# A change to a kernel

A Trainium2 kernel in raw Bass. Each change is traced through the code before it is run; then its result is given, and at the end why.

## The inputs

From the reference program:

~~~python
D_MODEL = 1024
BATCH = 1
SEQ = 512
DEPTH = 2
N_GROUPS = 4
GROUP_WIDTH = D_MODEL // N_GROUPS
D_MIX = N_GROUPS * GROUP_WIDTH
HEAD_DIM = 64
N_HEADS_G = GROUP_WIDTH // HEAD_DIM
RWKV_LORA = 32
RWKV_DECAY_SCALE = math.exp(-0.5)
RWKV_LNX_EPS = 64e-5
RWKV_IN = 3 * GROUP_WIDTH + 2 * RWKV_LORA
RWKV_COLS = RWKV_IN + GROUP_WIDTH
BRANCH_COLS = 4 * GROUP_WIDTH
W_IN_COLS = RWKV_COLS + 3 * BRANCH_COLS
CONV_WIDTH = 3
MOBA_BLOCK = 256
MOBA_TOPK = 3
MOBA_QBLOCK = 128
RET_CHUNK = 128
REL_BUCKETS = 32
REL_MAX_DIST = 128
NORM_EPS = 1e-6
kernel_name = "hymba_style_rwkv7_conv_moba_retnet_hybrid"
_drawn_inputs = setup_inputs
def setup_inputs(seed: int = 0) -> dict:
    key = jax.random.key(seed)
    ks = jax.random.split(key, 17)
    f32 = jnp.float32
    nrm = lambda k, shape: jax.random.normal(k, shape, f32)
    G, L = GROUP_WIDTH, RWKV_LORA
    return {
        "x": nrm(ks[0], (BATCH, SEQ, D_MODEL)),
        "norm_w": 1.0 + 0.02 * nrm(ks[1], (DEPTH, D_MODEL)),
        "w_in": nrm(ks[2], (DEPTH, D_MODEL, W_IN_COLS)) * D_MODEL ** -0.5,
        "w_out": nrm(ks[3], (DEPTH, D_MIX, D_MODEL)) * D_MIX ** -0.5,
        "rwkv_mu": jax.random.uniform(ks[4], (DEPTH, RWKV_IN), f32),
        "rwkv_w0": 0.5 * nrm(ks[5], (DEPTH, G)),
        "rwkv_w2": nrm(ks[6], (DEPTH, L, G)) * 0.5 * L ** -0.5,
        "rwkv_a0": 0.5 * nrm(ks[7], (DEPTH, G)),
        "rwkv_a2": nrm(ks[8], (DEPTH, L, G)) * 0.5 * L ** -0.5,
        "rwkv_k_k": 0.85 + 0.05 * nrm(ks[9], (DEPTH, G)),
        "rwkv_k_a": 1.0 + 0.05 * nrm(ks[10], (DEPTH, G)),
        "rwkv_r_k": 0.1 * nrm(ks[11], (DEPTH, N_HEADS_G, HEAD_DIM)),
        "rwkv_lnx_w": 1.0 + 0.02 * nrm(ks[12], (DEPTH, G)),
        "rwkv_lnx_b": 0.02 * nrm(ks[13], (DEPTH, G)),
        "conv_w": nrm(ks[14], (DEPTH, CONV_WIDTH, G)) * CONV_WIDTH ** -0.5,
        "rel_bias": 0.5 * nrm(ks[15], (REL_BUCKETS, N_HEADS_G)),
        "final_norm_w": 1.0 + 0.02 * nrm(ks[16], (D_MODEL,)),
    }
def setup_inputs(seed=0):
    import zlib
    import numpy as np
    out = dict(_drawn_inputs(seed))
    spreads = {}
    factors = {'rwkv_k_k': 8.0,
     'rwkv_lnx_w': 6.953,
     'rwkv_lnx_b': 6.882,
     'final_norm_w': 8.165,
     'rel_bias': 3.522}
    for name, (base, spread) in spreads.items():
        noise = np.random.default_rng([zlib.crc32(name.encode()), seed]).standard_normal(out[name].shape)
        drawn = base * np.exp(spread * noise) if base else spread * noise
        out[name] = __import__('jax').numpy.asarray(drawn.astype(out[name].dtype))
    for name, factor in factors.items():
        out[name] = (out[name] * factor).astype(out[name].dtype)
    return out
~~~

## The kernel

This version passes the check below. Parts that the changes do not touch are left out, as marked.

~~~python
import math
from contextlib import ExitStack
import numpy as np
import concourse.bass as bass
from concourse import mybir
F32 = mybir.dt.float32
F32R = mybir.dt.float32r
I32 = mybir.dt.int32
U8 = mybir.dt.uint8
ALU = mybir.AluOpType
ACT = mybir.ActivationFunctionType
AX_X = mybir.AxisListType.X
P = 128
DEPTH = 2
T = 512
D = 1024
G = 256
HEADS = 4
N = 64
NT = T // P
KT = D // P
CH = 64
# ... lines 23 to 25 left out
BUCKETS = 32
DECAY = math.exp(-0.5)
NORM_EPS = 1e-6
LNX_EPS = 64e-5
MASKED = -1e30
LEVELS = [1, 2, 4, 8, 16, 32]
RAW, HI, LO = 3, 3, 2
DIST = T + P
# ... lines 34 to 40 left out
TILES = ["k0", "k1", "wa", "r0", "r1", "v0", "v1", "rwkv_g0", "rwkv_g1",
         "rq0", "rq1", "rk0", "rk1", "rv0", "rv1", "ret_g0", "ret_g1",
         "mq0", "mq1", "mk0", "mk1", "mv0", "mv1", "moba_g0", "moba_g1",
# ... lines 44 to 56 stand in the diff
    COL[_n] = (_at, _at + _w)
    _at += _w
N_CONST = _at
# ... lines 60 to 69 left out
    for kind, job in [("copy", j) for j in ("mq0", "mq1", "mk0", "mk1", "mv0", "mv1")] + [(("gate", "moba", 0), 0), (("gate", "moba", 1), 0)] \
# ... lines 71 to 85 left out
    after = {1: [("chunk_g",)], 2: [("chunk_h",)], 3: [("chunk_q",), ("chain", 1)], 4: [("chunk_y1",), ("chain", 2)], 5: [("chain", 3)],
             6: [("chain", 4)], 7: [("chain", 5)], 8: [("chain", 6)], 9: [("chunk_y",)], 10: [("ln_mean",)], 11: [("ln_square",)],
             12: [("ln_var",)], 13: [("ln_recip", 0)], 14: [("ln_recip", 1)], 15: [("ln_scale",)], 16: [("rwkv_finish",)], 17: []}
# ... lines 89 to 98 left out
def project_name(step):
    kind = step[0]
    if kind == "gate":
        return f"{step[1]}_g{step[2]}"
    if kind in ("conv_c", "conv_h", "conv_b"):
        return {"conv_c": "cc", "conv_h": "ch", "conv_b": "cb"}[kind] + str(step[1])
    return step[1]
# ... lines 106 to 113 stand in the diff
        if name not in projections:
            layer.append((name, len(projections) % 2, readers))
            projections.append(name)
    turn = [0]
    def any6(name, readers=1, banks=(2, 3, 4, 5, 6, 7)):
        layer.append((name, banks[turn[0] % len(banks)], readers))
# ... lines 120 to 126 stand in the diff
        elif kind == "shift":
            proj(step[1], 2)
        elif kind == "copy":
# ... lines 130 to 192 left out
        elif kind == "ret_stat":
            layer += [("ret_ms0", 2, 1), ("ret_ms1", 3, 1)]
        elif kind == "project_out":
# ... lines 196 to 206 stand in the diff
    for part, names in (("pro", pro), ("layer", per_layer), ("epi", epi)):
# ... lines 208 to 224 left out
    with ExitStack() as ctx:
# ... lines 226 to 228 left out
        XY = sb("x_or_y", [P, KT, T])
        act_hi = sb("act_hi", [P, KT, T], F32R)
        act_lo = sb("act_lo", [P, KT, T], F32R)
# ... lines 232 to 234 left out
        PG = 1040
        pages = sb("pages", [P, 25 * PG])
        cst = sb("constants", [P, N_CONST])
        lmask = sb("level_mask", [P, 2, len(LEVELS), CH], U8)
        bias = sb("bias", [P, HEADS, T])
        par = sb("params", [P, DEPTH, N_PAR])
        der = sb("params_derived", [P, DEPTH, N_DER])
        lora_w = sb("lora_w", [2 * LORA, DEPTH, G])
        small = sb("small", [P, 32])
        w_end = sb("chunk_decay", [P, 2, NCH])
        def page(i, n=1):
            return pages[:, i * PG:(i + n - 1) * PG + 1024]
        def pair(i):
            return page(i).rearrange("p (a t) -> p a t", a=2)
        def half(i, j):
            return pages[:, i * PG + 512 * j:i * PG + 512 * (j + 1)]
        def const(name):
            a, b = COL[name]
            return cst[:, a:b]
        ident, head_mean, all_mean = const("ident"), const("head_mean"), const("all_mean")
        R, K, V, TH, TA, KN, PI = (pair(i) for i in (0, 1, 2, 3, 4, 5, 7))
        Pd = pages[:, 6 * PG:7 * PG].rearrange("p (a c t) -> p a c t", a=2, c=NCH)
        AR = pages[:, 8 * PG:8 * PG + 2048].rearrange("p (x a t) -> p x a t", x=2, a=2)
        WA = page(10)[:, 0:T]
        KF = pair(24)
        RRAW, MVRAW = pair(24), pair(10)
        BA = pages[:, 11 * PG:11 * PG + 2048].rearrange("p (m x i) -> p m x i", m=MATS, x=2)
        rows = {n: page(i).rearrange("p (t c) -> p t c", t=NT)
                for n, i in (("bet", 13), ("kap", 14), ("v", 15), ("mv", 2), ("rv", 23))}
        SC = pages[:, 16 * PG:16 * PG + MATS * 320].rearrange("p (m c) -> p m c", m=MATS)
        MQ, MK = pair(4), pair(7)
# ... lines 266 to 271 stand in the diff
        Y1 = pair(24)
        CU = pages[:, 23 * PG:24 * PG].rearrange("p (a t) -> p a t", a=2)
# ... lines 274 to 276 left out
        def s(name):
            if name not in sem:
                sem[name] = ctx.enter_context(nc.semaphore(name))
            return sem[name]
# ... lines 281 to 290 left out
        def at(name, layer, n=None):
            return s(name), layer * SIGNALS[name] + (SIGNALS[name] if n is None else n)
        def full(job, layer):
            b, nf, _, _ = locate(job, layer)
            return bank_full[b], nf + 1
        def read(job, layer, n=None):
            b, _, nr, readers = locate(job, layer)
            return bank_read[b], nr + (readers if n is None else n)
        def ps(job, layer):
            return bank[locate(job, layer)[0]]
        def done(job, layer):
            return bank_read[locate(job, layer)[0]]
        def unit(u):
            h, blk = divmod(u, NT)
            return h, h // 2, slice(64 * (h % 2), 64 * (h % 2) + 64), blk
        block = ctx.enter_context(nc.Block())
        @block.sync
# ... lines 308 to 316 stand in the diff
                if i >= RAW:
                    sp.wait_ge(s("w_split"), i - RAW + 1)
                if j < len(TILES):
                    c = TILE_COLS[TILES[j]]
                    src = w_in[layer, :, c:c + P]
# ... lines 322 to 358 stand in the diff
                    j = i - layer * n_stream
                    if j == len(TILES) + 4:
                        for k, m in enumerate(Y_ORDER):
# ... lines 362 to 367 stand in the diff
                    for k in range(RAW):
                        load_weights(i)
                        i += 1
                    for m in range(KT):
# ... lines 372 to 388 stand in the diff
                    pool.wait_ge(*full(STREAM[before[1]], before[0]))
                for a in range(2):
                    k = slice(a * H, (a + 1) * H)
                    raw = w_raw[:, i % RAW, k, :]
                    pool.tensor_tensor(w_hi[:, i % HI, k, :], raw, const("one").unsqueeze(2).to_broadcast([P, H, P]), ALU.mult).then_inc(s("w_high"), 1)
# ... lines 394 to 402 left out
        def _(pe):
            mm = pe.matmul
            def begin(job, layer):
                b, nf, nr, _ = locate(job, layer)
                if nr > 0:
                    pe.wait_ge(bank_read[b], nr)
                return bank[b]
# ... lines 410 to 443 stand in the diff
                    i = layer * len(STREAM) + STREAM.index(job)
# ... lines 445 to 449 left out
                    if job in ("k0", "out0"):
                        pe.wait_ge(*at("y_split" if is_out else "h_split", layer, n + 1))
# ... lines 452 to 458 left out
                def first_half(job):
                    begun.add(job)
                    for n in range(KT // 2):
                        product(job, n)
# ... lines 463 to 468 stand in the diff
                        product("k1", n)
                def shift(job):
                    if job not in ("k0", "k1"):
                        project(job)
                def copy(job):
                    project(job)
                def gate(group, p):
                    project(f"{group}_g{p}")
                def conv_c(p):
                    project(f"cc{p}")
                def conv_h(p):
                    project(f"ch{p}")
# ... lines 481 to 486 stand in the diff
                        end(mm(b[:, :], head_mean, KN[:, p, :], start=True, stop=True), f"kk{p}", layer)
                def lora():
                    pe.wait_ge(*at("lora_in", layer))
# ... lines 490 to 493 left out
                def bonus():
                    for p in range(2):
                        pe.wait_ge(*at("rkv", layer, p + 1))
                        b = begin(f"bonus{p}", layer)
                        end(mm(b[:, :], head_mean, R[:, p, :], start=True, stop=True), f"bonus{p}", layer)
                def to_rows(what):
                    src = {"v": V, "kap": PI, "bet": TA, "alp": AR[:, 0], "mv": MVRAW, "rv": MVRAW}[what]
                    for p in range(2):
# ... lines 502 to 505 left out
                        else:
                            pe.wait_ge(*at({"kap": "kappa", "bet": "beta", "alp": "alpha"}[what], layer))
# ... lines 508 to 694 left out
                def ln_var():
                    for p in range(2):
                        pe.wait_ge(*at("ln_sq", layer, p + 1))
                        b = begin(f"var{p}", layer)
                        end(mm(b[:, :], head_mean, LNS[:, p, :], start=True, stop=True), f"var{p}", layer)
                def ret_stat():
                    for p in range(2):
                        pe.wait_ge(*at("ret_sq", layer, p + 1))
                        b = begin(f"ret_ms{p}", layer)
# ... lines 704 to 714 stand in the diff
                           chain=chain, chunk_y=chunk_y, retain=retain,
                           ln_mean=ln_mean, ln_var=ln_var, ret_stat=ret_stat, project_out=project_out)
# ... lines 717 to 767 stand in the diff
                def shift(job):
                    act.wait_ge(*full(job, layer))
                    dst = {"k": K, "r": R, "v": V}[job[0]][:, int(job[1]), :] if job != "wa" else WA
# ... lines 771 to 776 stand in the diff
                    for p in range(2):
                        act.wait_ge(*read(f"k{p}", layer))
                        go(KN[:, p, :], K[:, p, :], ACT.Square, scale=par[:, layer, KKP + p:KKP + p + 1]).then_inc(s("kk_sq"), 1)
                def kk_norm():
                    for p in range(2):
                        act.wait_ge(*full(f"kk{p}", layer))
                        go(KN[:, p, :], ps(f"kk{p}", layer)[:, :], ACT.Sqrt, scale=64.0).then_inc(done(f"kk{p}", layer), 1)
                def lora_tanh():
                    act.wait_ge(*read("wa", layer))
                    go(WA[0:LORA], WA[0:LORA], ACT.Tanh).then_inc(s("lora_in"), 1)
# ... lines 787 to 792 left out
                def decay_exp():
                    for p in range(2):
                        act.wait_ge(*at("decay_sum", layer, p + 1))
                        src = TH[:, p, :].rearrange("p (c t) -> p c t", t=CH)
                        go(Pd[:, p, :, 1:CH + 1], src, ACT.Exp, scale=-0.5 * DECAY).then_inc(s("decay_exp"), 1)
                        go(PI[:, p, :], TH[:, p, :], ACT.Exp, scale=0.5 * DECAY).then_inc(s("decay_exp"), 1)
                def gate(group, p):
# ... lines 800 to 804 left out
                def copy(job):
                    act.wait_ge(*full(job, layer))
                    p = int(job[2])
                    if job == "rq0":
                        act.wait_ge(*at("kappa", layer))
                    if job[:2] == "rk":
                        act.wait_ge(*at("rotated", layer, 1 + p))
# ... lines 812 to 818 left out
                    go(dst, ps(job, layer)[:, :], ACT.Copy).then_inc(done(job, layer), 1)
                def to_rows(what):
                    for p in range(2):
                        job = f"rows_{what}{p}"
                        act.wait_ge(*full(job, layer))
                        src = ps(job, layer)[:, :]
# ... lines 825 to 829 left out
                        else:
                            if what == "rv" and p == 0 and layer == 0:
                                act.wait_ge(s("bias_out"), 16)
                            if what == "mv":
# ... lines 834 to 839 stand in the diff
                        ins = go(TiT[:, 8 * m:8 * m + 8, :], const("eye64").unsqueeze(1).to_broadcast([P, 8, CH]), ACT.Copy)
# ... lines 841 to 848 left out
                def attend(g):
                    if 1 <= g <= 16:
                        w = ((g - 1) % NT + 1) * P
                        act.wait_ge(*full(f"pt{g - 1}", layer))
                        go(PT[:, g % 2, 0:w], ps(f"pt{g - 1}", layer)[:, 0:w], ACT.Copy).then_inc(done(f"pt{g - 1}", layer), 1)
                    if g <= 15:
                        pb = PB[:, g % 2, 0:(g % NT + 1) * P]
                        act.wait_ge(*at("logit_max", layer, g + 1))
                        go(pb, pb, ACT.Exp, bias=small[:, g % 2:g % 2 + 1], accum_out=small[:, 2 + g % 2:3 + g % 2]).then_inc(s("prob"), 1)
                def conv_c(p):
# ... lines 859 to 861 left out
                    go(CU[:, p, 2:T + 2], ps(f"cc{p}", layer)[:, :], ACT.Copy).then_inc(done(f"cc{p}", layer), 1)
# ... lines 863 to 886 left out
                            go(RSB[:, u % 2, P:w], ps(f"rs{u}", layer)[:, P:w], ACT.Copy, scale=const("k_decay")[:, u:u + 1])\
# ... lines 888 to 899 left out
                        go(LNS[:, p, :], ps(f"var{p}", layer)[:, :], ACT.Sqrt, bias=const("eps")[:, 1:2]).then_inc(done(f"var{p}", layer), 1)
                def ret_root():
                    for p in range(2):
                        act.wait_ge(*read(f"ret_ms{p}", layer))
                        go(RSQ[:, p, :], RSQ[:, p, :], ACT.Sqrt).then_inc(s("ret_root"), 1)
                def split_y(k):
# ... lines 906 to 909 left out
                    else:
                        act.wait_ge(*at({0: "y_rwkv", 1: "y_conv", 3: "y_ret"}[k // 2], layer, k % 2 + 1))
                    go(act_hi[:, k, :], XY[:, k, :], ACT.Copy).then_inc(s("y_hi"), 1)
                def project_out(m):
                    square_x(layer, m)
                run = dict(norm=norm, shift=shift, kk_square=kk_square, kk_norm=kk_norm, lora_tanh=lora_tanh, lora=lora,
# ... lines 916 to 923 left out
        def _(dve):
            tt, ts, stt = dve.tensor_tensor, dve.tensor_scalar, dve.scalar_tensor_tensor
            n_step = [0]
            def mark(ins):
                n_step[0] += 1
                ins.then_inc(s("dve_step"), 1)
# ... lines 930 to 970 stand in the diff
                def shift(job):
# ... lines 972 to 978 left out
                def kk_norm():
# ... lines 980 to 983 left out
                    for p in range(2):
                        stt(KN[:, p, :], K[:, p, :], par[:, layer, KKP + p:KKP + p + 1], KN[:, p, :], ALU.mult, ALU.mult).then_inc(s("kk_unit"), 1)
                def decay_scan():
# ... lines 987 to 989 left out
                    for p in range(2):
                        dve.tensor_tensor_scan(TH[:, p, :], const("chunk_reset"), TH[:, p, :], 0.0, ALU.mult, ALU.add).then_inc(s("decay_sum"), 1)
# ... lines 992 to 1019 left out
                def gate(group, p):
# ... lines 1021 to 1029 left out
                            tt(SC[:, t * HEADS + 2 * p + hh, :], ps(job, layer)[:, 0:320], const("score_mask"), ALU.mult).then_inc(done(job, layer), 1)
# ... lines 1031 to 1034 left out
                    link(dve.tensor_copy(Ti, const("eye64").unsqueeze(1).to_broadcast([P, MATS, CH])))
# ... lines 1036 to 1082 left out
                def conv_c(p):
# ... lines 1084 to 1086 left out
                def conv_h(p):
# ... lines 1088 to 1110 left out
                            ins = tt(par8(GT, c)[:, p], chunk_ps(f"g{c}")[:, p], const("eye64").unsqueeze(1).to_broadcast([P, NT, N]), ALU.add)
# ... lines 1112 to 1144 left out
                        stt(RSB[:, u % 2, 0:P], ps(f"rs{u}", layer)[:, 0:P], const("k_decay")[:, u:u + 1], const("causal"), ALU.mult, ALU.mult)\
# ... lines 1146 to 1177 left out
                def split_y(k):
                    dve.wait_ge(*at("y_hi", layer, Y_ORDER.index(k) + 1))
                    tt(act_lo[:, k, :], XY[:, k, :], act_hi[:, k, :].bitcast(F32), ALU.subtract).then_inc(s("y_split"), 1)
                def project_out(m):
# ... lines 1182 to 1187 stand in the diff
                           conv_out=conv_out, chunk_g=chunk_g, chunk_h=chunk_h, chunk_q=chunk_q, chain=chain, chunk_y=chunk_y,
                           retain=retain, ln_mean=ln_mean, ret_stat=ret_stat, ret_recip=ret_recip, ret_finish=ret_finish,
                           ln_recip=ln_recip, ln_scale=ln_scale, rwkv_finish=rwkv_finish, split_y=split_y,
                           project_out=project_out, decay_exp=pads)
                for name, *args in STEPS:
                    if name in run:
                        run[name](*args)
def shape_constants():
    c = {}
# ... lines 1197 to 1203 stand in the diff
    rot[i[0::2], i[1::2]] = 1.0
    c["rot"] = rot
    c["causal"] = i[:, None] <= i[None, :]
    a, b = np.arange(P)[:, None] % CH, np.arange(CH)[None, :]
    c["score_mask"] = np.concatenate([a < b, a <= b, a < b, a <= b, b < a], axis=1)
    c["eye64"] = a == b
    gamma = 1.0 - 2.0 ** (-5.0 - np.arange(HEADS))
    pos = np.arange(T)
    c["k_decay"] = np.stack([gamma[h] ** -(kb * P + i.astype(np.float64)) * N ** -0.5 for h in range(HEADS) for kb in range(NT)], axis=1)
    c["eps"] = np.tile([[NORM_EPS, LNX_EPS]], (P, 1))
    c["chunk_reset"] = np.tile(pos % CH != 0, (P, 1))
    theta = (1.0 / (10000.0 ** np.linspace(0.0, 1.0, N // 2, dtype=np.float32))).astype(np.float32)
    angle = (pos.astype(np.float32)[None, :] * theta[:, None]).astype(np.float32).astype(np.float64)
    angle = angle[(i % N) // 2]
    c["cos"], c["sin"] = np.cos(angle), np.sin(angle)
    c["ret_eps"] = np.concatenate([NORM_EPS * gamma[2 * p + i[:, None] // N] ** (-2.0 * pos[None, :]) for p in range(2)], axis=1)
    consts = np.concatenate([np.asarray(c[n], np.float32) for n, _ in CONSTS], axis=1)
# ... lines 1221 to 1236 stand in the diff
    import numpy as _np
# ... lines 1238 to 1241 left out
    def give(name, a):
        a = _np.ascontiguousarray(a)
        arrays[f"in_{name}_dram"] = a
# ... lines 1245 to 1251 stand in the diff
    args.append(nc.dram_tensor("out_0_dram", (1, T, D), F32, kind="ExternalOutput").ap())
# ... lines 1253 to 1255 left out
~~~

## The check

Each version is built for the chip and then run in the instruction-level simulator with its race detector on. The run must end, and the outputs must be finite and agree with the reference within bounds. A version can fail by a data race, a semaphore race, a deadlock, NaN or inf, wrong values, a read of memory that it has not written, or a refusal by the build. The simulator fills memory that was never written with NaN and refuses most reads of bytes that still belong to an earlier tile.

## Change 1, to the kernel above

~~~diff
--- before.py
+++ after.py
@@ -44,13 +44,13 @@
          "cc0", "cc1", "ch0", "ch1", "cb0", "cb1", "conv_g0", "conv_g1"]
 OUT_TILES = [f"out{m}" for m in range(KT)]
 STREAM = TILES + OUT_TILES
-MU, W0, A0, KKP, KAP, RKP, LNW, LNB, CONVW, NORMW, FNORM = 0, 7, 9, 11, 13, 15, 17, 19, 21, 27, 35
-N_PAR = 43
+MU, W0, A0, KKP, KAP, RKP, LNW, LNB, CONVW, NORMW = 0, 7, 9, 11, 13, 15, 17, 19, 21, 27
+N_ROWS, N_PAR = 27, 35
 MU_ROW = {"r0": 0, "r1": 1, "k0": 2, "k1": 3, "v0": 4, "v1": 5, "wa": 6}
 MUC, HW0, HA0, KA2, KA1 = 0, 7, 9, 11, 13
 N_DER = 15
-CONSTS = [("ident", 128), ("head_mean", 128), ("all_mean", 128), ("one", 1), ("rot", 128), ("causal", 128),
-          ("score_mask", 320), ("eye64", 64), ("k_decay", 16), ("eps", 2),
+CONSTS = [("ident", 128), ("eps", 2), ("one", 1), ("head_mean", 128), ("all_mean", 1), ("rot", 128), ("causal", 128),
+          ("score_mask", 320), ("eye64", 64), ("k_decay", 16),
           ("chunk_reset", 512), ("cos", 512), ("sin", 512), ("ret_eps", 1024)]
 COL, _at = {}, 0
 for _n, _w in CONSTS:
@@ -106,8 +106,7 @@
 Y_ORDER = [6, 7, 4, 5, 0, 1, 2, 3]
 STEPS = layer_steps()
 def bank_jobs():
-    pro = [("params0", 6, 1), ("params1", 7, 1), *((f"bias_row{h}{j}", 4 + j, 1) for h in range(HEADS) for j in range(2))]
-    pro += [(f"x_in{m}", (3, 4, 5, 6, 7)[m % 5], 1) for m in range(KT)] + [("stat", 2, 1)]
+    pro = [("norm_cols", 7, 1)] + [(f"x_in{m}", m, 1) for m in range(KT)] + [("params0", 3, 1), ("params1", 4, 1)]
     layer = []
     projections = []
     def proj(name, readers):
@@ -120,7 +119,9 @@
         turn[0] += 1
     for step in STEPS:
         kind = step[0]
-        if kind == "k_pair":
+        if kind == "norm":
+            layer.append(("rn", 2, 0))
+        elif kind == "k_pair":
             proj("k0", 2), proj("k1", 2)
         elif kind == "first_half":
             proj(step[1], 2 if "_g" in step[1] else 1)
@@ -196,11 +197,11 @@
             proj(f"out{step[1]}", 1)
             if step[1] == KT - 1:
                 layer.append(("stat", 2, 1))
-    epi = [(f"row{t}{half}", 3 + (2 * t + half) % 5, 1) for t in range(NT) for half in range(2)]
+    epi = [(f"row{m}", 3 + m % 5, 1) for m in range(KT)]
     return pro, layer, epi
 def trunk_kernel(nc, x, norm_w, w_in, w_out, rwkv_mu, rwkv_w0, rwkv_w2, rwkv_a0, rwkv_a2, rwkv_k_k,
                  rwkv_k_a, rwkv_r_k, rwkv_lnx_w, rwkv_lnx_b, conv_w, rel_bias, final_norm_w,
-                 consts, level_masks, bucket_onehot, x_scratch, bias_scratch, out):
+                 consts, level_masks, x_scratch, bias_scratch, out):
     pro, per_layer, epi = bank_jobs()
     place = {}
     full_count, read_count = [0] * 8, [0] * 8
@@ -266,6 +267,13 @@
         Ti, TiT, Xm = (page(i).rearrange("p (m c) -> p m c", m=MATS) for i in (3, 5, 6))
         RQ, RK = pair(21), pair(22)
         bias_rows = pages[:, 21 * PG:21 * PG + HEADS * DIST].rearrange("p (h c) -> p h c", h=HEADS)
+        bias_table = pages[:, 21 * PG + HEADS * DIST:21 * PG + HEADS * DIST + BUCKETS * HEADS].rearrange("p (b h) -> p b h", h=HEADS)
+        out_rows = pages[:, 17 * PG:(17 + NT) * PG].rearrange("p (t c) -> p t c", c=PG)
+        norm_rows = page(10)[0:DEPTH * KT, 0:P]
+        par_rows = page(24)[0:N_ROWS, 0:DEPTH * P].rearrange("r (l c) -> r l c", l=DEPTH)
+        mask_words = page(11)[:, 0:2 * len(LEVELS) * CH].bitcast(I32)
+        fnorm = page(2)
+        mean_sq, root, rms = small[:, 8:12], small[:, 12:16], small[:, 16:20]
         UW = pages[:, 21 * PG:21 * PG + 2048].rearrange("p (m x i) -> p m x i", m=MATS, x=2)
         GT, HP, ST = (page(i).rearrange("p (a c i) -> p a c i", a=2, c=NCH) for i in (5, 3, 6))
         RSB, PB, PT = pair(1), pair(1), pair(10)
@@ -308,9 +316,9 @@
         def _(sp):
             def load(dst, src, name):
                 sp.dma_start(dst, src).then_inc(s(name), 16)
-            load(cst[:, 0:COL["rot"][0]], consts[:, 0:COL["rot"][0]], "const_a")
-            for t in range(NT):
-                load(page(17 + t), x[0, t * P:(t + 1) * P, :], f"x_loaded{t}")
+            a0, a1 = COL["ident"][0], COL["one"][1]
+            load(cst[:, a0:a1], consts[:, a0:a1], "const_a")
+            load(norm_rows, norm_w.rearrange("l (k c) -> (l k) c", c=P), "norm_loaded")
             n_stream = len(STREAM)
             def load_weights(i):
                 layer, j = divmod(i, n_stream)
@@ -322,37 +330,38 @@
                 else:
                     src = w_out[layer, :, (j - len(TILES)) * P:(j - len(TILES) + 1) * P]
                 sp.dma_start(w_raw[:, i % RAW, :, :], src.rearrange("(k p) c -> p k c", p=P)).then_inc(s(f"w_loaded{i % RAW}"), 16)
-            prow = page(13)[0:N_PAR, 0:DEPTH * P].rearrange("r (l c) -> r l c", l=DEPTH)
+            def load_x(t):
+                load(page(17 + t), x[0, t * P:(t + 1) * P, :], f"x_loaded{t}")
+            load_x(0)
             load_weights(0)
+            load_x(1)
+            load_weights(1)
+            load_x(2)
+            load_x(3)
             sp.wait_ge(s("par_clear"), 1)
             rws = lambda a, n: a.rearrange("l (r c) -> r l c", c=P)[0:n]
-            load(prow[0:6], rws(rwkv_mu[:, 0:768], 6), "par_loaded")
-            load(prow[6:7, :, 0:64], rwkv_mu[:, 768:832].rearrange("l (r c) -> r l c", r=1), "par_loaded")
+            load(par_rows[0:6], rws(rwkv_mu[:, 0:768], 6), "par_loaded")
+            load(par_rows[6:7, :, 0:64], rwkv_mu[:, 768:832].rearrange("l (r c) -> r l c", r=1), "par_loaded")
             for r0, a in ((W0, rwkv_w0), (A0, rwkv_a0), (KKP, rwkv_k_k), (KAP, rwkv_k_a), (LNW, rwkv_lnx_w), (LNB, rwkv_lnx_b)):
-                load(prow[r0:r0 + 2], rws(a, 2), "par_loaded")
-            load(prow[RKP:RKP + 2], rwkv_r_k.rearrange("l (r h) n -> r l (h n)", r=2), "par_loaded")
-            load(prow[CONVW:CONVW + 6], conv_w.rearrange("l j (p c) -> (j p) l c", p=2), "par_loaded")
-            load(prow[NORMW:NORMW + 8], rws(norm_w, 8), "par_loaded")
-            for l in range(DEPTH):
-                load(prow[FNORM:FNORM + 8, l, :], final_norm_w.rearrange("(r c) -> r c", c=P), "par_loaded")
-            load(page(14)[0:BUCKETS, 0:HEADS], rel_bias, "bias_in")
-            load(page(14)[BUCKETS:BUCKETS + 1, 0:HEADS], bucket_onehot[BUCKETS:BUCKETS + 1, DIST:DIST + HEADS], "bias_in")
-            load(page(15)[0:BUCKETS + 1, 0:DIST], bucket_onehot[:, 0:DIST], "bias_in")
-            load(cst[:, COL["rot"][0]:], consts[:, COL["rot"][0]:], "const_b")
-            load(page(16)[:, 0:2 * len(LEVELS) * CH].bitcast(I32), level_masks, "const_b")
+                load(par_rows[r0:r0 + 2], rws(a, 2), "par_loaded")
+            load(par_rows[RKP:RKP + 2], rwkv_r_k.rearrange("l (r h) n -> r l (h n)", r=2), "par_loaded")
+            load(par_rows[CONVW:CONVW + 6], conv_w.rearrange("l j (p c) -> (j p) l c", p=2), "par_loaded")
+            load_weights(2)
+            load(bias_table, rel_bias.partition_broadcast(P), "bias_in")
+            load(cst[:, a1:], consts[:, a1:], "const_b")
+            load(mask_words, level_masks, "const_b")
             load(lora_w[0:LORA], rwkv_w2.rearrange("l k c -> k l c"), "const_b")
             load(lora_w[LORA:2 * LORA], rwkv_a2.rearrange("l k c -> k l c"), "const_b")
-            for i in range(1, RAW):
-                load_weights(i)
-            for j in range(2):
-                sp.wait_ge(*read(f"bias_row{HEADS - 1}{j}", -1))
-            load(bias_scratch.rearrange("h q c -> q h c")[:, :, 0:DIST], bias_rows, "bias_out")
-            sp.wait_ge(s("bias_out"), 16)
-            skewed = bias_scratch.rearrange("h q c -> h (q c)")[:, 0:P * DIST].rearrange("h (q c) -> q h c", c=DIST)
-            load(bias[:, :, :], skewed[:, :, P - 1:P - 1 + T], "bias_back")
-            for m in range(KT):
-                sp.wait_ge(*read(f"x_in{m}", -1))
-                load(x_scratch[m], XY[:, m, :], "x_spill")
+            def spill_first_x():
+                for m in range(KT):
+                    sp.wait_ge(*read(f"x_in{m}", -1))
+                    load(x_scratch[m], XY[:, m, :], "x_spill")
+            def skew_bias():
+                sp.wait_ge(s("bias_rows"), 1)
+                load(bias_scratch.rearrange("h q c -> q h c")[:, :, 0:DIST], bias_rows, "bias_out")
+                sp.wait_ge(s("bias_out"), 16)
+                skewed = bias_scratch.rearrange("h q c -> h (q c)")[:, 0:P * DIST].rearrange("h (q c) -> q h c", c=DIST)
+                load(bias[:, :, :], skewed[:, :, P - 1:P - 1 + T], "bias_back")
             i = RAW
             for layer in range(DEPTH):
                 while i < (layer + 1) * n_stream:
@@ -362,6 +371,13 @@
                             sp.wait_ge(*at("y_split", layer, k + 1))
                             sp.wait_ge(s("x_spill"), 16 * KT * (layer + 1))
                             load(XY[:, m, :], x_scratch[m], f"x_back{m}")
+                    if i == 2 * RAW:
+                        spill_first_x()
+                    if i == 3 * RAW:
+                        skew_bias()
+                    if layer == DEPTH - 1 and j == len(TILES):
+                        sp.wait_ge(*full("moba_y1", layer))
+                        load(fnorm, final_norm_w.rearrange("(r d) -> r d", r=1)[0].partition_broadcast(P), "fnorm_loaded")
                     load_weights(i)
                     i += 1
                 if layer < DEPTH - 1:
@@ -372,17 +388,24 @@
                         sp.wait_ge(*read(f"out{m}", layer))
                         load(x_scratch[m], XY[:, m, :], "x_spill")
             for t in range(NT):
-                for hf in range(2):
-                    sp.wait_ge(*read(f"row{t}{hf}", DEPTH))
+                sp.wait_ge(s(f"scaled{t}"), 1)
                 sp.dma_start(out[0, t * P:(t + 1) * P, :], page(17 + t)).then_inc(s("stored"), 16)
             sp.wait_ge(s("stored"), 16 * NT)
         @block.gpsimd
         def _(pool):
-            pool.memset(page(13)[0:N_PAR, 0:DEPTH * P], 0.0).then_inc(s("par_clear"), 1)
+            pool.memset(par_rows, 0.0).then_inc(s("par_clear"), 1)
             H = KT // 2
             pool.wait_ge(s("const_a"), 16)
             n_stream = len(STREAM)
+            def bias_by_distance():
+                pool.memset(bias_rows[:, :, T:DIST], MASKED)
+                pool.wait_ge(s("bias_in"), 16)
+                for bucket, start, stop in bucket_runs():
+                    ins = pool.tensor_copy(bias_rows[:, :, start:stop], bias_table[:, bucket, :].unsqueeze(2).to_broadcast([P, HEADS, stop - start]))
+                ins.then_inc(s("bias_rows"), 1)
             for i in range(DEPTH * n_stream):
+                if i == 3:
+                    bias_by_distance()
                 pool.wait_ge(s(f"w_loaded{i % RAW}"), 16 * (i // RAW + 1))
                 if i >= HI:
                     before = divmod(i - HI, n_stream)
@@ -410,34 +433,32 @@
             def end(ins, job, layer):
                 ins.then_inc(bank_full[locate(job, layer)[0]], 1)
             pe.wait_ge(s("const_a"), 16)
-            pe.wait_ge(s("par_loaded"), 16 * 13)
-            for l in range(DEPTH):
-                b = begin(f"params{l}", -1)
-                end(pe.transpose(b[:, 0:N_PAR], page(13)[0:N_PAR, l * P:(l + 1) * P], ident[0:N_PAR, 0:N_PAR]), f"params{l}", -1)
-            pe.wait_ge(s("bias_in"), 48)
-            for h in range(HEADS):
-                for j in range(2):
-                    b = begin(f"bias_row{h}{j}", -1)
-                    end(mm(b[:, 0:DIST // 2], page(14)[0:BUCKETS + 1, h:h + 1].to_broadcast([BUCKETS + 1, P]),
-                           page(15)[0:BUCKETS + 1, j * (DIST // 2):(j + 1) * (DIST // 2)], start=True, stop=True), f"bias_row{h}{j}", -1)
-            for m in range(KT):
-                b = begin(f"x_in{m}", -1)
+            pe.wait_ge(s("norm_loaded"), 16)
+            b = begin("norm_cols", -1)
+            end(pe.transpose(b[:, 0:DEPTH * KT], norm_rows, ident[0:DEPTH * KT, 0:DEPTH * KT]), "norm_cols", -1)
+            for t in range(NT):
+                pe.wait_ge(s(f"x_loaded{t}"), 16)
+                for m in range(KT):
+                    b = begin(f"x_in{m}", -1) if t == 0 else ps(f"x_in{m}", -1)
+                    ins = pe.transpose(b[:, t * P:(t + 1) * P], page(17 + t)[:, m * P:(m + 1) * P], ident)
+                    if t == NT - 1:
+                        end(ins, f"x_in{m}", -1)
+            def stat(layer, m):
+                b = begin("stat", layer) if m == 0 else ps("stat", layer)
+                pe.wait_ge(s("x_sq"), layer * KT + m + 1)
                 for t in range(NT):
-                    if m == 0:
-                        pe.wait_ge(s(f"x_loaded{t}"), 16)
-                    ins = pe.transpose(b[:, t * P:(t + 1) * P], page(17 + t)[:, m * P:(m + 1) * P], ident)
-                end(ins, f"x_in{m}", -1)
-            def stat(layer, m):
-                if m == 0:
-                    begin("stat", layer)
-                pe.wait_ge(s("x_sq"), (layer + 1) * KT + m + 1)
-                ins = mm(ps("stat", layer)[:, :], all_mean, half(24, m % 2), start=m == 0, stop=m == KT - 1)
+                    ins = mm(b[:, t:t + 1], half(24, m % 2)[:, t * P:(t + 1) * P], const("all_mean"),
+                             start=m == 0 and t == 0, stop=m == KT - 1, skip_group_check=True)
                 if m < KT - 1:
                     ins.then_inc(s("x_sq_used"), 1)
                 else:
                     end(ins, "stat", layer)
-            for m in range(KT):
-                stat(-1, m)
+            def row(m):
+                pe.wait_ge(*read(f"out{m}", DEPTH - 1))
+                b = begin(f"row{m}", DEPTH)
+                for t in range(NT):
+                    ins = pe.transpose(b[:, t * P:(t + 1) * P], XY[:, m, t * P:(t + 1) * P], ident)
+                end(ins, f"row{m}", DEPTH)
             for layer in range(DEPTH):
                 begun = set()
                 def product(job, n):
@@ -463,6 +484,17 @@
                 def project(job):
                     for n in range(KT // 2 if job in begun else 0, KT):
                         product(job, n)
+                def norm():
+                    pe.wait_ge(s("rms"), layer + 1)
+                    b = begin("rn", layer)
+                    for t in range(NT):
+                        ins = mm(b[:, t * P:(t + 1) * P], rms[:, t:t + 1].to_broadcast([P, P]), ident, start=True, stop=True)
+                    end(ins, "rn", layer)
+                    if layer == 0:
+                        pe.wait_ge(s("par_loaded"), 16 * 10)
+                        for l in range(DEPTH):
+                            b = begin(f"params{l}", -1)
+                            end(pe.transpose(b[:, 0:N_ROWS], par_rows[:, l, :], ident[0:N_ROWS, 0:N_ROWS]), f"params{l}", -1)
                 def k_pair():
                     for n in range(KT):
                         product("k0", n)
@@ -481,6 +513,8 @@
                 def conv_b(p):
                     project(f"cb{p}")
                 def kk_square():
+                    if layer == 0:
+                        pe.wait_ge(s("const_b"), 16 * 4)
                     for p in range(2):
                         pe.wait_ge(*at("kk_sq", layer, p + 1))
                         b = begin(f"kk{p}", layer)
@@ -704,11 +738,11 @@
                         end(mm(b[:, :], head_mean, RSQ[:, p, :], start=True, stop=True), f"ret_ms{p}", layer)
                 def project_out(m):
                     project(f"out{m}")
-                    if m > 0:
-                        stat(layer, m - 1)
-                    if m == KT - 1:
-                        stat(layer, m)
-                run = dict(k_pair=k_pair, first_half=first_half, shift=shift, copy=copy, gate=gate, conv_c=conv_c, conv_h=conv_h,
+                    for n in (m - 1, m) if m == KT - 1 else (m - 1,) if m > 0 else ():
+                        if layer == DEPTH - 1:
+                            row(n)
+                        stat(layer, n)
+                run = dict(norm=norm, k_pair=k_pair, first_half=first_half, shift=shift, copy=copy, gate=gate, conv_c=conv_c, conv_h=conv_h,
                            conv_b=conv_b, kk_square=kk_square, lora=lora, bonus=bonus, to_rows=to_rows, scores=scores,
                            inverse_x=inverse_x, inverse_y=inverse_y, rotate=rotate, attend=attend,
                            chunk_b=chunk_b, chunk_uw=chunk_uw, chunk_g=chunk_g, chunk_h=chunk_h, chunk_q=chunk_q, chunk_y1=chunk_y1,
@@ -717,51 +751,37 @@
                 for name, *args in STEPS:
                     if name in run:
                         run[name](*args)
-            for t in range(NT):
-                for hf in range(2):
-                    b = begin(f"row{t}{hf}", DEPTH)
-                    for j in range(4):
-                        m = 4 * hf + j
-                        if t == 0:
-                            pe.wait_ge(*at("h_raw", DEPTH, m + 1))
-                        ins = pe.transpose(b[:, j * P:(j + 1) * P], half(13 + m // 2, m % 2)[:, t * P:(t + 1) * P], ident)
-                    end(ins, f"row{t}{hf}", DEPTH)
         @block.scalar
         def _(act):
             go = act.activation
-            act.wait_ge(s("const_b"), 16 * 4)
-            for l in range(DEPTH):
-                act.wait_ge(*full(f"params{l}", -1))
-                go(par[:, l, :], ps(f"params{l}", -1)[:, 0:N_PAR], ACT.Copy).then_inc(done(f"params{l}", -1), 1)
-            for h in range(HEADS):
-                for j in range(2):
-                    act.wait_ge(*full(f"bias_row{h}{j}", -1))
-                    go(bias_rows[:, h, j * (DIST // 2):(j + 1) * (DIST // 2)], ps(f"bias_row{h}{j}", -1)[:, 0:DIST // 2], ACT.Copy)\
-                        .then_inc(done(f"bias_row{h}{j}", -1), 1)
+            act.wait_ge(s("const_a"), 16)
+            for t in range(NT):
+                act.wait_ge(s(f"x_loaded{t}"), 16)
+                go(page(12), page(17 + t), ACT.Square, scale=D ** -0.5, accum_out=mean_sq[:, t:t + 1]).then_inc(s("x_mean"), 1)
+                act.wait_ge(s("x_mean"), t + 1)
+            go(root, mean_sq, ACT.Sqrt, bias=const("eps")[:, 0:1]).then_inc(s("root"), 1)
+            act.wait_ge(*full("norm_cols", -1))
+            go(par[:, :, NORMW:NORMW + KT], ps("norm_cols", -1)[:, 0:DEPTH * KT].rearrange("p (l k) -> p l k", l=DEPTH), ACT.Copy)\
+                .then_inc(done("norm_cols", -1), 1)
+            for m in range(1, KT, 2):
+                act.wait_ge(*full(f"x_in{m}", -1))
+                go(XY[:, m, :], ps(f"x_in{m}", -1)[:, :], ACT.Copy).then_inc(done(f"x_in{m}", -1), 1)
             def square_x(layer, m):
-                if layer < 0:
-                    act.wait_ge(*read(f"x_in{m}", -1))
-                else:
-                    act.wait_ge(*read(f"out{m}", layer))
+                act.wait_ge(*read(f"out{m}", layer))
                 if m >= 2:
-                    act.wait_ge(s("x_sq_used"), (layer + 1) * (KT - 1) + m - 1)
-                elif layer >= 0:
+                    act.wait_ge(s("x_sq_used"), layer * (KT - 1) + m - 1)
+                go(half(24, m % 2), XY[:, m, :], ACT.Square).then_inc(s("x_sq"), 1)
+            for layer in range(DEPTH + 1):
+                if layer > 0:
                     act.wait_ge(*full("stat", layer - 1))
-                go(half(24, m % 2), XY[:, m, :], ACT.Square).then_inc(s("x_sq"), 1)
-            for m in range(KT):
-                square_x(-1, m)
-            for layer in range(DEPTH + 1):
-                def root_of_mean():
-                    act.wait_ge(*full("stat", layer - 1))
-                    go(half(0, 0), ps("stat", layer - 1)[:, :], ACT.Sqrt, bias=const("eps")[:, 0:1]).then_inc(done("stat", layer - 1), 1)
+                    go(root, ps("stat", layer - 1)[:, 0:NT], ACT.Sqrt, bias=const("eps")[:, 0:1]).then_inc(done("stat", layer - 1), 1)
                 if layer == DEPTH:
-                    root_of_mean()
-                    for t in range(NT):
-                        act.wait_ge(*full(f"row{t}0", DEPTH))
-                        go(page(17 + t)[:, 0:T], ps(f"row{t}0", DEPTH)[:, :], ACT.Copy).then_inc(done(f"row{t}0", DEPTH), 1)
+                    act.wait_ge(s("rms"), DEPTH + 1)
+                    act.wait_ge(*read(f"row{KT - 1}", DEPTH))
+                    for t in (1, 3):
+                        go(page(17 + t), page(17 + t), ACT.Copy, scale=rms[:, t:t + 1]).then_inc(s(f"scaled{t}"), 1)
                     break
                 def norm():
-                    root_of_mean()
                     for k in range(KT):
                         act.wait_ge(*at("h_raw", layer, k + 1))
                         go(act_hi[:, k, :], half(13 + k // 2, k % 2), ACT.Copy).then_inc(s("h_hi"), 1)
@@ -771,6 +791,10 @@
                     n = 64 if job == "wa" else P
                     c = MUC + MU_ROW[job]
                     if job == "k0":
+                        if layer == 0:
+                            for l in range(DEPTH):
+                                act.wait_ge(*full(f"params{l}", -1))
+                                go(par[:, l, 0:N_ROWS], ps(f"params{l}", -1)[:, 0:N_ROWS], ACT.Copy).then_inc(done(f"params{l}", -1), 1)
                         act.wait_ge(s("derived"), 5)
                     go(dst[0:n], ps(job, layer)[0:n, :], ACT.Identity, scale=der[0:n, layer, c:c + 1]).then_inc(done(job, layer), 1)
                 def kk_square():
@@ -834,6 +858,8 @@
                                 act.wait_ge(*read(f"bonus{p}", layer))
                             go(rows[what][:, :, p * P:(p + 1) * P], src.rearrange("p (t c) -> p t c", t=NT), ACT.Copy).then_inc(done(job, layer), 1)
                 def inverse_start():
+                    if layer == 0:
+                        act.wait_ge(s("const_b"), 16 * 4)
                     act.wait_ge(*full("scores311", layer))
                     act.wait_ge(*at("rho", layer))
                     for m in range(2):
@@ -930,41 +956,58 @@
                 return n_step[0]
             def link(ins):
                 dve.wait_ge(s("dve_step"), mark(ins))
-            dve.wait_ge(s("const_b"), 16 * 4)
-            link(dve.tensor_copy(lmask[:].rearrange("p a l c -> p (a l c)"), page(16)[:, 0:2 * len(LEVELS) * CH].bitcast(I32)))
-            for l in range(DEPTH):
-                dve.wait_ge(*read(f"params{l}", -1))
-            for c, n, src, a, b in ((MUC, 7, MU, -1.0, 1.0), (HW0, 2, W0, 0.5, 0.0), (HA0, 2, A0, 0.5, 0.0),
-                                    (KA2, 2, KAP, 0.5, 0.0), (KA1, 2, KAP, -0.5, 1.0)):
-                ts(der[:, :, c:c + n], par[:, :, src:src + n], a, b, ALU.mult, ALU.add).then_inc(s("derived"), 1)
-            dve.wait_ge(s("derived"), 5)
-            for m in range(KT):
+            def reciprocal_of_root(layer):
+                if layer > 0:
+                    dve.wait_ge(*read("stat", layer - 1))
+                else:
+                    dve.wait_ge(s("root"), 1)
+                dve.reciprocal(rms, root).then_inc(s("rms"), 1)
+            reciprocal_of_root(0)
+            for m in range(0, KT, 2):
                 dve.wait_ge(*full(f"x_in{m}", -1))
                 dve.tensor_copy(XY[:, m, :], ps(f"x_in{m}", -1)[:, :]).then_inc(done(f"x_in{m}", -1), 1)
+            dve.wait_ge(*read("norm_cols", -1))
+            def evacuate_row(m):
+                if m == 0:
+                    dve.wait_ge(s("fnorm_loaded"), 16)
+                dve.wait_ge(*full(f"row{m}", DEPTH))
+                tt(out_rows[:, :, m * P:(m + 1) * P], ps(f"row{m}", DEPTH)[:, :].rearrange("p (t c) -> p t c", t=NT),
+                   fnorm[:, m * P:(m + 1) * P].unsqueeze(1).to_broadcast([P, NT, P]), ALU.mult).then_inc(done(f"row{m}", DEPTH), 1)
             for layer in range(DEPTH + 1):
-                def scaled(k, weight_col):
-                    l = min(layer, DEPTH - 1)
-                    stt(half(13 + k // 2, k % 2), XY[:, k, :], par[:, l, weight_col + k:weight_col + k + 1], half(0, 0), ALU.mult, ALU.mult)\
+                def scaled(k):
+                    stt(half(13 + k // 2, k % 2), XY[:, k, :], par[:, layer, NORMW + k:NORMW + k + 1], ps("rn", layer)[:, :], ALU.mult, ALU.mult)\
                         .then_inc(s("h_raw"), 1)
                 def low(k):
                     dve.wait_ge(*at("h_hi", layer, k + 1))
-                    tt(act_lo[:, k, :], half(13 + k // 2, k % 2), act_hi[:, k, :].bitcast(F32), ALU.subtract).then_inc(s("h_split"), 1)
+                    ins = tt(act_lo[:, k, :], half(13 + k // 2, k % 2), act_hi[:, k, :].bitcast(F32), ALU.subtract)
+                    ins.then_inc(s("h_split"), 1)
                 def norm():
-                    dve.wait_ge(*read("stat", layer - 1))
-                    link(dve.reciprocal(half(0, 0), half(0, 0)))
+                    dve.wait_ge(*full("rn", layer))
                     for k in range(KT):
-                        scaled(k, NORMW)
+                        if layer == 0 and k % 2:
+                            dve.wait_ge(*read(f"x_in{k}", -1))
+                        scaled(k)
                         if k >= 1:
                             low(k - 1)
                     low(KT - 1)
+                    if layer == 0:
+                        derive()
+                def derive():
+                    for l in range(DEPTH):
+                        dve.wait_ge(*read(f"params{l}", -1))
+                    for c, n, src, a, b in ((MUC, 7, MU, -1.0, 1.0), (HW0, 2, W0, 0.5, 0.0), (HA0, 2, A0, 0.5, 0.0),
+                                            (KA2, 2, KAP, 0.5, 0.0), (KA1, 2, KAP, -0.5, 1.0)):
+                        ts(der[:, :, c:c + n], par[:, :, src:src + n], a, b, ALU.mult, ALU.add).then_inc(s("derived"), 1)
+                    dve.wait_ge(s("derived"), 5)
+                    dve.wait_ge(s("const_b"), 16 * 4)
+                    link(dve.tensor_copy(lmask[:].rearrange("p a l c -> p (a l c)"), mask_words))
+                if layer > 0:
+                    reciprocal_of_root(layer)
                 if layer == DEPTH:
-                    dve.wait_ge(*read("stat", layer - 1))
-                    link(dve.reciprocal(half(0, 0), half(0, 0)))
-                    for k in range(KT):
-                        scaled(k, FNORM)
-                    for t in range(NT):
-                        dve.wait_ge(*full(f"row{t}1", DEPTH))
-                        dve.tensor_copy(page(17 + t)[:, T:2 * T], ps(f"row{t}1", DEPTH)[:, :]).then_inc(done(f"row{t}1", DEPTH), 1)
+                    dve.wait_ge(*read(f"row{KT - 1}", DEPTH))
+                    dve.wait_ge(s("rms"), DEPTH + 1)
+                    for t in (0, 2):
+                        ts(page(17 + t), page(17 + t), rms[:, t:t + 1], None, ALU.mult).then_inc(s(f"scaled{t}"), 1)
                     break
                 def pads():
                     dve.memset(Pd[:, :, :, 0:1], 1.0).then_inc(s("pads"), 1)
@@ -1182,6 +1225,9 @@
                     dve.wait_ge(*full(f"out{m}", layer))
                     dve.wait_ge(s(f"x_back{m}"), 16 * (layer + 1))
                     tt(XY[:, m, :], XY[:, m, :], ps(f"out{m}", layer)[:, :], ALU.add).then_inc(done(f"out{m}", layer), 1)
+                    if layer == DEPTH - 1:
+                        for n in (m - 1, m) if m == KT - 1 else (m - 1,) if m > 0 else ():
+                            evacuate_row(n)
                 run = dict(norm=norm, shift=shift, kk_norm=kk_norm, decay_scan=decay_scan, factors=factors, bonus=bonus,
                            gate=gate, scores=scores, inverse_start=inverse_start, inverse_y=inverse_y, rotate=rotate,
                            attend=attend, attend_out=attend_out, conv_c=conv_c, conv_h=conv_h, conv_b=conv_b,
@@ -1197,7 +1243,7 @@
     i = np.arange(P)
     c["ident"] = np.eye(P)
     c["head_mean"] = (i[:, None] // N == i[None, :] // N) / N
-    c["all_mean"] = np.full((P, P), 1.0 / D)
+    c["all_mean"] = np.full((P, 1), 1.0 / D)
     c["one"] = np.ones((P, 1))
     rot = np.zeros((P, P))
     rot[i[1::2], i[0::2]] = -1.0
@@ -1221,16 +1267,15 @@
     levels = np.stack([(a // (2 * n) == b // (2 * n)) & (a // n % 2 == 1) & (b // n % 2 == 0) for n in LEVELS], axis=1)
     levels_t = np.stack([(a // (2 * n) == b // (2 * n)) & (a // n % 2 == 0) & (b // n % 2 == 1) for n in LEVELS], axis=1)
     level_masks = np.stack([levels, levels_t], axis=1).reshape(P, -1).astype(np.int32)
-    dist = T - 1 - np.arange(DIST)
+    return consts, level_masks
+def bucket_runs():
+    dist = T - 1 - np.arange(T)
     exact = BUCKETS // 2
     d_f = np.maximum(dist, 1).astype(np.float32)
     large = exact + (np.log(d_f / exact) / math.log(P / exact) * (BUCKETS - exact)).astype(np.int32)
     bucket = np.where(dist < exact, dist, np.minimum(large, BUCKETS - 1))
-    bucket = np.where(dist < 0, BUCKETS, bucket)
-    onehot = np.zeros((BUCKETS + 1, DIST + HEADS), np.float32)
-    onehot[bucket, np.arange(DIST)] = 1.0
-    onehot[BUCKETS, DIST:] = MASKED
-    return consts, level_masks, onehot
+    starts = [0] + [i for i in range(1, T) if bucket[i] != bucket[i - 1]] + [T]
+    return [(int(bucket[a]), a, b) for a, b in zip(starts, starts[1:])]
 _INS = ["x", "norm_w", "w_in", "w_out", "rwkv_mu", "rwkv_w0", "rwkv_w2", "rwkv_a0", "rwkv_a2", "rwkv_k_k",
         "rwkv_k_a", "rwkv_r_k", "rwkv_lnx_w", "rwkv_lnx_b", "conv_w", "rel_bias", "final_norm_w"]
 def kernel(**inputs):
@@ -1245,7 +1290,7 @@
         args.append(nc.dram_tensor(f"in_{name}_dram", a.shape, mybir.dt.from_np(a.dtype), kind="ExternalInput").ap())
     for name in _INS:
         give(name, inputs[name])
-    for name, a in zip(("consts", "level_masks", "bucket_onehot"), shape_constants()):
+    for name, a in zip(("consts", "level_masks"), shape_constants()):
         give(name, a)
     args.append(nc.dram_tensor("x_scratch", (KT, P, T), F32, kind="Internal").ap())
     args.append(nc.dram_tensor("bias_scratch", (HEADS, P, DIST + 1), F32, kind="Internal").ap())
~~~

### Trace

1. Hunks in order.
- Tables: N_PAR 35, N_ROWS 27, `all_mean` one column, `ident, eps, one` first.
- Bank jobs: norm_cols (7), x_in0..7 (banks 0..7), params (3, 4), `("rn", 2, 0)`, row0..7 (banks 3..7).
- Views: bias_table, out_rows (17..20), norm_rows (10), par_rows (24), mask_words (11), fnorm (2), small[:, 8:20].
- SP: new load order, spill at i=6, bias skew at i=9, fnorm load, stores after `scaled{t}`.
- Pool: bias rows built at i=3.
- PE: transposes by t, one-column stat, row, norm, params, const_b waits.
- ACT: token mean squares, odd x_in copies, late params, final scaling.
- DVE: reciprocal into rms, even x_in copies, rn from PSUM, derive, evacuate_row.
- Host: bucket_runs replaces the one-hot.

2. Constants. const_a carries columns 0..130: ident 0..127, eps 128..129, one 130. Pool needs `one`, ACT needs eps, PE needs ident; all three wait on const_a. The rest arrives with four const_b loads (cst, mask, two lora_w), matching `16 * 4`. PE's first head_mean use is kk_square, which waits. PE lora follows lora_in, hence DVE's read of wa, hence derive, which waits const_b. ACT's eye64 use waits in inverse_start.

3. Parameters. par_loaded has 1 + 1 + 6 + 1 + 1 = 10 loads, matching `16 * 10`. Rows 0..26 are cleared, then loaded after par_clear. norm_rows has 16 rows (l k); its transpose fills columns 27..34 for both layers, while the later copy fills 0..26. Could derive deadlock with ACT? ACT waits full k0, which needs h_split 8; DVE issues low(7) before derive. ACT then copies params and waits derived 5. No cycle results.

4. Prologue banks. norm_cols takes bank 7; at t=0, m=7 `begin` waits for its read. ACT reads it after four squares that depend only on x loads. Bank 3 gets x_in3 then params0, bank 4 x_in4 then params1, each begun after the earlier read. Each x_in bank is signalled full only at t=3.

5. Mean square. ACT sums (x / 32)^2 into small[:, 8+t], and waits x_mean t+1 each trip, which also orders rewrites of page 12. The root then reads all four columns. DVE waits root 1 and writes rms. `rms[:, t:t+1].to_broadcast([P, P])` against ident gives out[i, j] = rms[j], the token factor needed by `scaled`.

6. Question: `("rn", 2, 0)` has no counted reader, so can bank 2 be rewritten while DVE reads it? Every `scaled` increments h_raw; ACT's h_hi for k=7 waits h_raw 8; low(7) follows h_hi 8; PE waits h_split up to 8 while doing k0. The only PE work between uses banks 3, 4 and k0's bank 0 or 1. At layer 1, `begin("rn")` waits for the stat read. The reads are covered.

7. Question: DVE copies even XY tiles and reads them itself, with explicit waits only for odd k; is the read after write covered? full rn comes from PE after bank_read[2] is 1, so the copy m=2 has completed, and m=0 before it on a strict FIFO queue (the Trainium skill's tensor engine page). XY4 and XY6 need more. low(0), before scaled(2), waits h_hi 1, reached only after scaled(0) completed, behind copies 4 and 6. scaled(4) and scaled(6) come later still. The PSUM input is the single one, which is legal.

8. Stat. Columns 0..3 of bank 2: start only at m=0, t=0. By the Trainium skill's PSUM page, that clears the bank's bits over all four quadrants, so t=1..3 at m=0 overwrite, and m=1..7 add. Squares[k, token] against 1/D gives one token mean per partition. x_sq is 8 per layer and x_sq_used 7: layer 1, m=2 waits 7+1=8, matching stat(1,0). For m<2 ACT has already waited full stat of the previous layer.

9. Bias. Pool fills columns 512..639 with MASKED and 0..511 by runs; shapes [P, 4, L] agree. bias_table lies at offset 2560..2687 from page 21, past the rows and inside page 23. The last copy increments bias_rows. Each Q7 core processes its share in order and completion waits for all eight, so this covers earlier instructions too. Could RQ in page 21 be written before bias_out finishes? SP waits bias_out before load_weights(9), and tile 9 is rq0, so its projection and copy come afterwards. Page 23 has the rv and conv users later. Pool at i=3 waits bias_in, issued without needing w_split: no deadlock.

10. Spill. At i=6 SP waits each x_in read; those reads need no weight. Waits before overwriting XY with y are among the left-out lines. The x_spill totals, 8 DMAs per layer, remain.

11. fnorm into page 2, which held rows mv. SP waits full moba_y1 before out0 weights. Could PE need out0 first? out0's products follow Y_ORDER 6, 7, 4, 5, so its third needs the moba output; all TILES weights are already loaded. No cycle shows. Whether another hidden view uses page 2 later is not visible.

12. Rows. PE row(m) waits the read of out m, then banks 3,4,5,6,7,3,4,5. row5 is issued after out6 and waits row0's read, done by DVE after add 1. At m=7 DVE adds, then evacuates 6 and 7, while PE issues row6, stat6, row7, stat7. ACT squares depend only on adds. out_rows overwrites pages 17..20 after out0 is full, hence after all y were split. SC's chunk users are upstream of that.

13. Tail. rms is incremented at layers 0, 1, 2: three, matching `DEPTH + 1`. ACT scales t=1,3 and DVE t=0,2, both after row7's read and the new rms. Each store waits its own scaled semaphore. Token, channel and weight indices agree.

14. Weighing: no printed line gives a certain fault. The riskiest access is DVE's own XY4 and XY6 read, closed by low's h_hi wait; next is uncounted rn, closed by the h_raw to h_split chain. Hidden page 2 and small-column users leave some risk. The forecast is a pass.

Verdict before the run: it passes the check (chance of passing: 79 in 100).

### Result

The version passed the check.

## Why change 1 passed

A near version deadlocked:

~~~text
DeadlockException: Deadlock detected!
simulate(): machine quiescent with 22 timeline(s) still parked — deadlock:
  core 0 I-104: parked on SemWait { wait: SyncWait { sync_type: semaphore, id: 129, ant_name: Some("w_split"), wait_mode: sem_ge_imm, wait_value: Some(6), wait_reg: None }, receive_overhead_ns: 0 }
  core 0 I-1243: parked on SemWait { wait: SyncWait { sync_type: semaphore, id: 110, ant_name: Some("bank2_read"), wait_mode: sem_ge_imm, wait_value: Some(2), wait_reg: None }, receive_overhead_ns: 29 }
[cut]
~~~

From that version to this one:

~~~diff
--- before.py
+++ after.py
@@ -121,5 +121,5 @@
         kind = step[0]
         if kind == "norm":
-            layer.append(("rn", 2, 1))
+            layer.append(("rn", 2, 0))
         elif kind == "k_pair":
             proj("k0", 2), proj("k1", 2)
~~~

The easiest place to break is `("rn", 2, 0)`, whose last number is how many increments of bank 2's read semaphore the next `begin` on that bank counts. DVE's reads of the rn result, in `scaled`, increment `h_raw`, not `bank2_read`, so zero is the honest count. In the prologue only x_in2 uses bank 2, and DVE's even copy gives one increment. `begin("rn")` therefore waits for 1, and the next job on the bank waits for 1 as well.

The near version wrote 1, raising the next target to 2 with no instruction to supply it. The message shows I-1243 parked on `bank2_read` at 2, likely PE's next `begin` there; it does not name the job. I-104 waits for `w_split` at 6, which fits SP's `i - RAW + 1` at i = 8, a likely downstream stall.

A zero count leaves reuse of bank 2 to another chain: `scaled(7)` raises `h_raw` to 8, ACT's `h_hi` for k = 7 waits for that, `low(7)` waits for `h_hi` and raises `h_split`, and PE waits for `h_split` at 8 in k0 before later work. Before that it begins only params0 and params1 (banks 3, 4, at layer 0) and k0 and k1 (banks 0, 1), whose products `k_pair` interleaves. The rule, that each counted reader needs its own increment, comes from the code, and the message confirms it.

On a chip. No chip run of this version is shown, and a pass in the simulator leaves that open.

The trace in hindsight. The forecast was right. Step 6 decided it: it saw that rn has no counted reader and closed the reuse of bank 2 through h_raw, h_hi and h_split. It did not say that a count of 1 would park the next `begin`, since nothing increments for rn. Step 8 is false for layer 0: "For m<2 ACT has already waited full stat of the previous layer" holds only for layer 1, because the wait sits under `if layer > 0` and no stat exists before layer 0. Step 6 left k1 out of the PE work before the last `h_split` wait: `k_pair` interleaves it with k0, but it uses bank 1, so the conclusion stands. Step 12's "ACT squares depend only on adds" is false for m >= 2, where `square_x` also waits for `x_sq_used` from PE's stat, as step 8 itself counted. The pass settles for the simulator the doubts of steps 10 and 11 about left-out XY waits and later users of page 2. Steps 9, 11 and 12 rested partly on left-out lines about page and SC users and the moba branch of `split_y`.

To carry over. When a job is added to a bank table that sets wait targets, match its reader count to the increments that its readers really make; if the count is zero, follow another semaphore chain from the last read to the bank's next writer.
